# Rescheduling of the expert loop's last pairs: weight prefetch order, early hidden transposes and drains, PSUM bank remapping for the final spread, and one token tile's stored rows added on TensorE

A Trainium2 kernel in raw Bass, reviewed for correctness before it was run.

## The reference

~~~python
import jax, jax.numpy as jnp
from jax import lax
import numpy as np
D_MODEL = 1024
BATCH = 1
SEQ = 512
DEPTH = 1
N_HEADS = 8
HEAD_DIM = 64
ATTN_WIDTH = N_HEADS * HEAD_DIM
MOBA_BLOCK = 256
MOBA_TOPK = 3
Q_CHUNK = 128
POOL_WINDOWS = (2, 4, 8, 16)
N_POOL_GROUPS = len(POOL_WINDOWS)
POOL_WIDTH = D_MODEL // 2
POOL_GROUP_IN = POOL_WIDTH // N_POOL_GROUPS
POOL_GROUP_OUT = D_MODEL // N_POOL_GROUPS
N_BRANCHES = 2
IN_PROJ_WIDTH = 3 * ATTN_WIDTH + POOL_WIDTH + N_BRANCHES * D_MODEL
N_EXPERT_GROUPS = 4
EXPERTS_PER_GROUP = 8
N_EXPERTS = N_EXPERT_GROUPS * EXPERTS_PER_GROUP
TOP_K_INNER = 2
EXPERT_HIDDEN = 256
N_ADA = 6
EPS = 1e-6
kernel_name = "hybrid_moba_pool_hiermoe_adaln"
def rmsnorm(x, g):
    xf = x.astype(jnp.float32)
    xf = xf * lax.rsqrt(jnp.mean(xf * xf, axis=-1, keepdims=True) + EPS)
    return (xf * g.astype(jnp.float32)).astype(x.dtype)
def modulate(h, shift, scale):
    return h * (1.0 + scale[:, None, :]) + shift[:, None, :]
def moba_attention(q, k, v):
    B, H, S, Dh = q.shape
    nb = -(-S // MOBA_BLOCK)
    pad = nb * MOBA_BLOCK - S
    k_pad = jnp.pad(k, ((0, 0), (0, 0), (0, pad), (0, 0)))
    v_pad = jnp.pad(v, ((0, 0), (0, 0), (0, pad), (0, 0)))
    k_blocks = k_pad.reshape(B, H, nb, MOBA_BLOCK, Dh)
    v_blocks = v_pad.reshape(B, H, nb, MOBA_BLOCK, Dh)
    k_mean = jnp.mean(k_blocks, axis=3)
    n_sel = min(MOBA_TOPK, max(nb - 1, 1))
    scale = HEAD_DIM ** -0.5
    n_chunks = S // Q_CHUNK
    b_ix = jnp.arange(B)[:, None, None, None]
    h_ix = jnp.arange(H)[None, :, None, None]
    block_ids = jnp.arange(nb)
    def one_chunk(ci):
        q0 = ci * Q_CHUNK
        qc = lax.dynamic_slice_in_dim(q, q0, Q_CHUNK, axis=2)
        own = q0 // MOBA_BLOCK
        q_pos = q0 + jnp.arange(Q_CHUNK)
        gate = jnp.einsum('bhqd,bhnd->bhqn', qc, k_mean).astype(jnp.float32)
        gate = jnp.where((block_ids < own)[None, None, None, :], gate, -jnp.inf)
        g_val, idx = lax.top_k(gate, n_sel)
        valid = jnp.isfinite(g_val)
        k_g = k_blocks[b_ix, h_ix, idx]
        v_g = v_blocks[b_ix, h_ix, idx]
        s_sel = jnp.einsum('bhqd,bhqksd->bhqks', qc, k_g).astype(jnp.float32) * scale
        s_sel = jnp.where(valid[..., None], s_sel, -jnp.inf)
        k_own = lax.dynamic_slice_in_dim(k_pad, own * MOBA_BLOCK, MOBA_BLOCK, axis=2)
        v_own = lax.dynamic_slice_in_dim(v_pad, own * MOBA_BLOCK, MOBA_BLOCK, axis=2)
        k_pos = own * MOBA_BLOCK + jnp.arange(MOBA_BLOCK)
        s_own = jnp.einsum('bhqd,bhsd->bhqs', qc, k_own).astype(jnp.float32) * scale
        s_own = jnp.where((k_pos[None, :] <= q_pos[:, None])[None, None], s_own, -jnp.inf)
        s_all = jnp.concatenate([s_sel.reshape(B, H, Q_CHUNK, n_sel * MOBA_BLOCK), s_own], axis=-1)
        p = jax.nn.softmax(s_all, axis=-1)
        p_sel = p[..., :n_sel * MOBA_BLOCK].reshape(B, H, Q_CHUNK, n_sel, MOBA_BLOCK).astype(v.dtype)
        p_own = p[..., n_sel * MOBA_BLOCK:].astype(v.dtype)
        return (jnp.einsum('bhqks,bhqksd->bhqd', p_sel, v_g)
                + jnp.einsum('bhqs,bhsd->bhqd', p_own, v_own))
    out = lax.map(one_chunk, jnp.arange(n_chunks))
    return out.transpose(1, 2, 0, 3, 4).reshape(B, H, S, Dh)
def pool_branch(p, w_pool, pool_scale):
    B, S, _ = p.shape
    pf = p.astype(jnp.float32).reshape(B, S, N_POOL_GROUPS, POOL_GROUP_IN)
    pos = jnp.arange(S)
    outs = []
    for gi, w in enumerate(POOL_WINDOWS):
        xg = pf[:, :, gi]
        cs = jnp.cumsum(xg, axis=1)
        lag = jnp.pad(cs, ((0, 0), (w, 0), (0, 0)))[:, :S]
        cnt = jnp.minimum(pos + 1, w).astype(jnp.float32)[None, :, None]
        outs.append((cs - lag) / cnt - xg)
    pooled = jnp.stack(outs, axis=2).astype(p.dtype)
    y = jnp.einsum('bsgc,gco->bsgo', pooled, w_pool).reshape(B, S, D_MODEL)
    return y * pool_scale
def hier_moe(h, w_router_g, b_router_g, w_router_e, b_router_e, w1, w3, w2):
    B, S, D = h.shape
    T = B * S
    t = h.reshape(T, D)
    g_logits = (t @ w_router_g).astype(jnp.float32) + b_router_g
    g_prob = jax.nn.softmax(g_logits, axis=-1)
    g_top, g_idx = lax.top_k(g_prob, 1)
    e_logits = ((t @ w_router_e).astype(jnp.float32) + b_router_e).reshape(T, N_EXPERT_GROUPS, EXPERTS_PER_GROUP)
    e_in = jnp.take_along_axis(e_logits, g_idx[:, :, None], axis=1)[:, 0]
    e_top, e_idx = lax.top_k(e_in, TOP_K_INNER)
    e_w = jax.nn.softmax(e_top, axis=-1) * g_top
    expert_id = g_idx * EXPERTS_PER_GROUP + e_idx
    combine = jnp.einsum('tk,tke->te', e_w, jax.nn.one_hot(expert_id, N_EXPERTS, dtype=jnp.float32))
    combine = combine.reshape(T, N_EXPERT_GROUPS, EXPERTS_PER_GROUP).astype(h.dtype)
    out = jnp.zeros((T, D), dtype=h.dtype)
    for g in range(N_EXPERT_GROUPS):
        a = jnp.einsum('td,edf->tef', t, w1[g])
        b = jnp.einsum('td,edf->tef', t, w3[g])
        hid = jax.nn.silu(a) * b * combine[:, g, :, None]
        out = out + jnp.einsum('tef,efd->td', hid, w2[g])
    return out.reshape(B, S, D)
def setup_inputs(seed: int = 0) -> dict:
    key = jax.random.key(seed)
    ks = jax.random.split(key, 24)
    f32 = jnp.float32
    L, D = DEPTH, D_MODEL
    def nrm(k, shape, s):
        return jax.random.normal(k, shape, f32) * s
    return {
        "x": nrm(ks[0], (BATCH, SEQ, D), 1.0),
        "c": nrm(ks[1], (BATCH, D), 1.0),
        "w_ada": nrm(ks[2], (L, D, N_ADA * D), 0.5 * D ** -0.5),
        "b_ada": nrm(ks[3], (L, N_ADA * D), 0.01),
        "norm1": 1.0 + nrm(ks[4], (L, D), 0.05),
        "w_in": nrm(ks[5], (L, D, IN_PROJ_WIDTH), D ** -0.5),
        "q_norm": 1.0 + nrm(ks[6], (L, HEAD_DIM), 0.05),
        "k_norm": 1.0 + nrm(ks[7], (L, HEAD_DIM), 0.05),
        "w_attn_up": nrm(ks[8], (L, ATTN_WIDTH, D), ATTN_WIDTH ** -0.5),
        "w_pool": nrm(ks[9], (L, N_POOL_GROUPS, POOL_GROUP_IN, POOL_GROUP_OUT), POOL_GROUP_IN ** -0.5),
        "pool_scale": 1.0 + nrm(ks[10], (L, D), 0.1),
        "w_out": nrm(ks[11], (L, D, D), D ** -0.5),
        "norm2": 1.0 + nrm(ks[12], (L, D), 0.05),
        "w_router_g": nrm(ks[13], (L, D, N_EXPERT_GROUPS), D ** -0.5),
        "b_router_g": nrm(ks[14], (L, N_EXPERT_GROUPS), 0.01),
        "w_router_e": nrm(ks[15], (L, D, N_EXPERTS), D ** -0.5),
        "b_router_e": nrm(ks[16], (L, N_EXPERTS), 0.01),
        "w1": nrm(ks[17], (L, N_EXPERT_GROUPS, EXPERTS_PER_GROUP, D, EXPERT_HIDDEN), D ** -0.5),
        "w3": nrm(ks[18], (L, N_EXPERT_GROUPS, EXPERTS_PER_GROUP, D, EXPERT_HIDDEN), D ** -0.5),
        "w2": nrm(ks[19], (L, N_EXPERT_GROUPS, EXPERTS_PER_GROUP, EXPERT_HIDDEN, D), EXPERT_HIDDEN ** -0.5),
    }
def reference(x, c, w_ada, b_ada, norm1, w_in, q_norm, k_norm, w_attn_up, w_pool, pool_scale,
              w_out, norm2, w_router_g, b_router_g, w_router_e, b_router_e, w1, w3, w2):
    B, S, D = x.shape
    c_act = jax.nn.silu(c)
    splits = [ATTN_WIDTH, 2 * ATTN_WIDTH, 3 * ATTN_WIDTH, 3 * ATTN_WIDTH + POOL_WIDTH,
              3 * ATTN_WIDTH + POOL_WIDTH + D_MODEL]
    for l in range(DEPTH):
        mod = c_act @ w_ada[l] + b_ada[l]
        sh1, sc1, g1, sh2, sc2, g2 = jnp.split(mod, N_ADA, axis=-1)
        h = modulate(rmsnorm(x, norm1[l]), sh1, sc1)
        z = h @ w_in[l]
        q, k, v, p_in, ga, gp = jnp.split(z, splits, axis=-1)
        q = rmsnorm(q.reshape(B, S, N_HEADS, HEAD_DIM), q_norm[l]).transpose(0, 2, 1, 3)
        k = rmsnorm(k.reshape(B, S, N_HEADS, HEAD_DIM), k_norm[l]).transpose(0, 2, 1, 3)
        v = v.reshape(B, S, N_HEADS, HEAD_DIM).transpose(0, 2, 1, 3)
        attn = moba_attention(q, k, v).transpose(0, 2, 1, 3).reshape(B, S, ATTN_WIDTH)
        branch_a = attn @ w_attn_up[l]
        branch_p = pool_branch(p_in, w_pool[l], pool_scale[l])
        merged = jax.nn.sigmoid(ga) * branch_a + jax.nn.sigmoid(gp) * branch_p
        x = x + g1[:, None, :] * (merged @ w_out[l])
        h = modulate(rmsnorm(x, norm2[l]), sh2, sc2)
        x = x + g2[:, None, :] * hier_moe(h, w_router_g[l], b_router_g[l], w_router_e[l], b_router_e[l],
                                          w1[l], w3[l], w2[l])
    return x
_drawn_inputs = setup_inputs
def setup_inputs(seed=0):
    import zlib
    import numpy as np
    out = dict(_drawn_inputs(seed))
    spreads = {}
    factors = {'b_ada': 4.5,
     'norm1': 5.324,
     'q_norm': 8.0,
     'k_norm': 8.0,
     'pool_scale': 3.319,
     'norm2': 3.939,
     'b_router_g': 8.0,
     'b_router_e': 8.0}
    for name, (base, spread) in spreads.items():
        noise = np.random.default_rng([zlib.crc32(name.encode()), seed]).standard_normal(out[name].shape)
        drawn = base * np.exp(spread * noise) if base else spread * noise
        out[name] = __import__('jax').numpy.asarray(drawn.astype(out[name].dtype))
    for name, factor in factors.items():
        out[name] = (out[name] * factor).astype(out[name].dtype)
    return out
~~~

## The kernel before

This version passed the check below.

Parts that the change does not touch are left out, as marked.

~~~python
from contextlib import ExitStack
import concourse.bass as bass
from concourse import mybir
F32 = mybir.dt.float32
F32R = mybir.dt.float32r
BF16 = mybir.dt.bfloat16
I32 = mybir.dt.int32
ALU = mybir.AluOpType
ACT = mybir.ActivationFunctionType
AX = mybir.AxisListType
P = 128
T, D = 512, 1024
TT, KT = T // P, D // P
HEADS, HD = 8, 64
AW = HEADS * HD
HP = AW // P
PW = D // 2
WINDOWS = (2, 4, 8, 16)
NG, EPG = 4, 8
E = NG * EPG
F = 256
FT = F // P
SLOTS = 64
PAIRS = E // 2
MAXB = 2 * T // SLOTS
EPS = 1e-6
NEG = -1e30
CH = 512
RING = 6
RING2 = 8
OUT_OF_BOUNDS = 4096
LAST = 2
STORED = PAIRS - LAST
def hybrid_trunk(nc, x, c, w_ada, b_ada, norm1, w_in, q_norm, k_norm, w_attn_up, w_pool, pool_scale, w_out,
                 norm2, w_router_g, b_router_g, w_router_e, b_router_e, w1, w3, w2, out):
    x_v = x.rearrange("b (t p) d -> (b t) p d", p=P)
    out_v = out.rearrange("b (t p) d -> (b t) p d", p=P)
    ada_v = w_ada.rearrange("l (p k) n -> (l p) k n", k=KT)
    bada_v = b_ada.rearrange("l (j p k) -> (l p) j k", k=KT, p=P)
    win_v = w_in.rearrange("l (k p) n -> (l p) k n", p=P)
# ... lines 41 to 45 left out
    xn2_d = nc.dram_tensor("xn2_scratch", (T, D), F32).ap()
    mod_d = nc.dram_tensor("mod_scratch", (2, D), F32).ap()
    y_d = nc.dram_tensor("y_scratch", (2 * T, D), F32).ap()
    y2_d = nc.dram_tensor("y_overflow", (2 * T, D), F32).ap()
    ctx = ExitStack()
    with ctx:
        def sb(name, shape, dt=F32):
            return ctx.enter_context(nc.sbuf_tensor(name, shape, dt))
        def sem(name):
            return ctx.enter_context(nc.semaphore(name))
        bank = ctx.enter_context(nc.psum_tensor("bank", [P, 8, CH], F32))
        xs = sb("xs", [P, TT, D])
        hT_at = nc.sbuf_base
        hT = sb("hT", [P, KT, T])
# ... lines 60 to 65 left out
        ROUTE = 3 * TT * E + 4 * E + 2 * TT
# ... lines 67 to 118 left out
        def w_out_high(h, k):
            if h == 0:
                return oH0[:, k, :]
            return oH1a[:, k, :] if k < KT // 2 else oH1b[:, k - KT // 2, :]
        def carve(base, start, *shape):
            n = 1
            for s in shape:
# ... lines 126 to 131 left out
        AR = arena[:, :]
        OU = late[:, 0:8192]
        MG = late[:, 8192:12288]
        mergedT = MG.rearrange("p (k t) -> p k t", k=KT)
        slot = [carve(AR, 0, 4096), OU[:, 0:4096], OU[:, 4096:8192], carve(AR, 4096, 4096),
                carve(AR, 18432, 4096)]
        qT = carve(AR, 8192, HP, T)
        kT = carve(AR, 10240, HP, T)
        vt = carve(AR, 12288, TT, AW)
        pT = carve(AR, 14336, 4, T)
        attnT = carve(AR, 16384, HP, T)
        sg = carve(AR, 18432, KT, T)
        qn = carve(AR, 22528, 2, AW)
        PT = carve(AR, 22528, 2, 2, TT, P)
        pw = sg[:, 2:4, :].rearrange("p a (b n) -> p (a b) n", b=2)
        ptmp = [sg[:, 4, :], sg[:, 5, :]]
        zeros = sg[:, 6, :]
        rows = [acc[:, v, 0:CH] for v in range(2)]
        sqbuf = probs[:, 0, 0, :]
        xn = MG.rearrange("p (t d) -> p t d", t=TT)
        xn2 = hT[:, :, :].rearrange("p a b -> p (a b)").rearrange("p (t d) -> p t d", t=TT)
        h2T = probs[:, :, :, :].rearrange("p a b c -> p (a b c)").rearrange("p (u k t) -> p u k t", u=2, k=KT)
        IDX_GROUPS = [range(0, 2), range(2, 4), range(4, PAIRS)]
        idx_bank = lambda g: bank[:, (4, 5, 7)[g], 192:]
        LASTW = TT * PAIRS
        first_bank = lambda k: bank[:, (0, 1, 3, 6)[k // 2], P * (k % 2):P * (k % 2 + 1)]
        HT = hT[:, :, :].rearrange("p a b -> p (a b)")
        PR = probs[:, :, :, :].rearrange("p a b c -> p (a b c)")
        xg = [HT[:, 0:D], HT[:, D:2 * D]]
        xgT = [carve(HT, 3072, KT, P), carve(HT, 2048, KT, P)]
        xg_of = lambda q: PR[:, D:2 * D] if q == 1 else xg[q % 2]
        xgT_of = lambda q: carve(PR, 0, KT, P) if q == 0 else xgT[q % 2]
        place0 = carve(g1b[:, :], 0, TT, 2, SLOTS)
        place = []
        for qs, starts in zip(IDX_GROUPS, ([g1b[:, 512 + 128 * t:] for t in range(TT)],
                                           [HT[:, 128 * t:] for t in range(TT)],
                                           [acc[:, 1, :], HT[:, 3072:], g1b[:, :], PR[:, 0:]])):
            e_ = 2 * len(qs)
            place.append([b[:, 0:e_ * SLOTS // 2].bitcast(BF16).rearrange("p (e s) -> p e s", e=e_) for b in starts])
        c32 = carve(PR, 1024, KT, 32)
        vecs = PR[0:32, 1280:1280 + P]
        halves = xv[:, 6:8]
        mod_rows = route[:, 0:CH]
        mod_cols = cols[:, 10:12, :]
        absb = carve(PR, 0, 2, CH)
        hs = [carve(g1b[:, :], 768, F), carve(g1b[:, :], 512, F)]
        hidT = carve(g1b[:, :], 0, 2, FT, P)
        th = carve(g1b[:, :], 0, 2, FT, SLOTS)
        sl = carve(g1b[:, :], 256, 2, FT, SLOTS)
        hid = carve(g1b[:, :], 512, 2, FT, SLOTS)
        iota_s = iotas[:, 0:SLOTS]
        iota_e = iotas[:, 64:64 + E]
        iota_g = iotas[:, 96:96 + NG]
        iota_b = iotas[:, 100:100 + MAXB]
        ring = [AR[:, 6144 * s:6144 * (s + 1)] for s in range(4)] + [late[:, 0:6144], late[:, 6144:12288]]
        w13 = [carve(r, 2048 if s == 1 else 0, 2, KT, F) for s, r in enumerate(ring)]
        w2s = [[r[:, a + D * ft:a + D * (ft + 1)] for ft in range(FT)]
               for r, a in [(r, 0 if s == 1 else 4096) for s, r in enumerate(ring)] + [(extra, 0)]]
        w2s.append([extra[:, 2 * D:3 * D], PR[:, 0:D]])
        yg = carve(AR, 12288, TT, 2, D)
        yHL = nc.alloc_sbuf_tensor_at("y_parts", [P, LAST, 2, D], F32R, offset=arena_at + 4 * 20480)
        spreadT = nc.alloc_sbuf_tensor_at("slot_to_token", [P, LAST, TT, P], F32R, offset=hT_at + 4 * 1024)
        iota_t = HT[:, 0:T]
        sm = ones[:, :]
        cws, toks = sm[:, 0:LAST], sm[:, LAST:2 * LAST]
        cwe, cwr = (sm[:, a:a + TT * 2 * LAST].rearrange("p (t e) -> p t e", t=TT) for a in (4, 20))
        cparts = sm[:, 36:60].bitcast(BF16).rearrange("p (t e c) -> p t e c", t=TT, c=3)
        RT = acc[:, :, :].rearrange("p a b -> p (a b)")
        def worker(base, size):
            used = [0]
            def take(*shape):
                n = 1
                for k in shape:
                    n *= k
                used[0] += n
                assert used[0] <= size
                return carve(base, used[0] - n, *shape)
            return take
        work = worker(RT, 2 * D)
# ... lines 211 to 213 left out
        maskm = work(TT * E // 2).bitcast(BF16).rearrange("p (t e) -> p t e", t=TT)
        sums = work(TT * PAIRS * 2).bitcast(BF16).rearrange("p (t q c) -> p t q c", t=TT, q=PAIRS)
        tokg = work(PAIRS)
        work = worker(route[:, :], ROUTE)
        oh1, oh2, rk = (work(TT, E) for _ in range(3))
# ... lines 219 to 225 left out
        CHUNKS = [("ada", 1, 0), ("ada", 1, 1), ("ada", 0, 0), ("ada", 0, 1), ("in", 0), ("in", 1), ("ada", 2, 0),
# ... lines 227 to 229 left out
        SLOT = [0, 1, 2, 3, 0, 1, 2, 4, 0, 2, 4, 1, 0, 0, 1, 1, 0, 0, 1, 1, 0, 1, 2]
        at = {k: n for n, k in enumerate(CHUNKS)}
        ADA_NOW = CHUNKS[:4]
        ADA = [k for k in CHUNKS[4:] if k[0] == "ada"]
        IN = [k for k in CHUNKS if k[0] == "in"]
        UNITS = 4 * len(IN)
        U_K, U_V, U_P, U_GP, U_GA = 4, 8, 12, 16, 24
# ... lines 237 to 240 left out
        STEPS = HP * TT
# ... lines 242 to 371 left out
        SMALL, LATE = 8, 6
        def overflow_count(eng):
            eng.wait_ge(xtab_ready, 1)
            return eng.value_load(xtab[0:1, MAXB:MAXB + 1], min_val=0, max_val=MAXB)
        def overflow_blocks(eng, n, body, before=None, after=None):
            with eng.If(n > 0):
                if before:
# ... lines 379 to 381 left out
                if after:
                    after()
        def all_pairs(step, before_last=None, near_end=None):
            for q in range(PAIRS):
                if q == PAIRS - RING // 2 and before_last:
# ... lines 387 to 392 left out
        SIDE = ([("g1", 0), ("g1", 1), ("cols", 1)] + [("B", m) for m in range(KT)]
                + [("cols", 0), ("g2", 0), ("g2", 1)] + [("A", m) for m in range(KT)])
        side_no = {k: n for n, k in enumerate(SIDE)}
        FIRST_A = side_no[("A", 0)]
# ... lines 397 to 407 left out
        def _(sp):
            sp.dma_start(cols[:, C_, :], c.rearrange("b (p k) -> (b p) k", k=KT)).then_inc(c_loaded, 16)
            for n, k in enumerate(CHUNKS):
                if n == 1:
                    for t in range(TT):
                        sp.dma_start(xs[:, t, :], x_v[t]).then_inc(x_loaded[t], 16)
                if n >= 4:
                    before = [m for m in range(n) if SLOT[m] == SLOT[n]]
# ... lines 416 to 458 left out
            def load2(e, fts=range(FT)):
                s = e % RING2
                if s < RING2 - 1:
                    if s < RING:
                        dst = ring[s][:, 0:2 * D] if s == 1 else ring[s][:, 4096:4096 + 2 * D]
                    else:
                        dst = extra[:, 0:2 * D]
                    sp.dma_start(dst, w2_v[e]).then_inc(w2_loaded[s], 16)
                else:
                    for ft in fts:
                        sp.dma_start(w2s[s][ft], w2_v[e][:, D * ft:D * (ft + 1)]).then_inc(w2_loaded[s], 16)
            def load_pair(e):
                sp.wait_ge(ab_done, e // 2 + 1 - RING // 2)
                for j in range(2):
                    load13(e + j, (e + j) % RING)
                load2_pair(e)
            def load2_pair(e):
                sp.wait_ge(y_done, e // 2 + 1 - RING2 // 2)
                for j in range(2):
                    load2(e + j)
            load13(0, 0)
            load2(0)
            load13(3, 3)
            load2(3)
            sp.wait_ge(yo_done, TT)
# ... lines 484 to 497 left out
            load2(5)
            for q in range(2):
                for half in range(2):
                    sp.wait_ge(*((ab_done, q + 1) if half else (ab_half, q + 1)))
                    for s in (2 * q, 2 * q + 1):
                        load13_half(RING + s, s, half)
            sp.wait_ge(idx_psum, len(IDX_GROUPS))
            load2(7, range(1, FT))
            load2_pair(RING2)
            for e in range(RING + 4, E, 2):
                load_pair(e)
            def overflow(b):
                e = sp.value_load(xtab[0:1, bass.ds(b, 1)], min_val=0, max_val=E - 1)
                for src, dst in ((w1_v, w13[0][:, 0].rearrange("p k f -> p (k f)")),
                                 (w3_v, w13[0][:, 1].rearrange("p k f -> p (k f)")),
                                 (w2_v, ring[0][:, 4096:4096 + 2 * D])):
                    sp.dma_start(dst, src[bass.ds(e, 1)].rearrange("o p n -> (o p) n")).then_inc(x_loaded_w, 16)
                sp.wait_ge(x_y, b + 1)
                sp.sem_inc(x_turns, 1)
            def rows_of(table, done):
                for t in range(TT):
                    sp.dma_start(yg[:, t], table[2 * P * t:2 * P * (t + 1), :].rearrange("(p j) d -> p j d", j=2)
                                 ).then_inc(done[t], 16)
            def overflow_zeros():
                sp.wait_ge(x_zeros, 1)
                sp.dma_start(y2_d.rearrange("(p n) d -> p n d", p=P),
                             ysb[1].unsqueeze(1).broadcast_to([P, 2 * T // P, D])).then_inc(y2_zeroed, 16)
            def overflow_rows():
                sp.wait_ge(x_all_stored, 1)
                for t in range(TT):
                    sp.dma_start(yg[:, t], y2_d[2 * P * t:2 * P * (t + 1), :].rearrange("(p j) d -> p j d", j=2)
                                 ).then_inc(y2_loaded, 16)
                sp.wait_ge(x_added, TT)
            for i in range(3):
                sp.wait_ge(y_stored[i], 16 * len(range(i, STORED, 3)))
            rows_of(y_d, yg_loaded)
            n_over = overflow_count(sp)
            sp.wait_ge(y_done, PAIRS)
            overflow_blocks(sp, n_over, overflow, overflow_zeros, overflow_rows)
            for n in range(2 * TT):
                t, w = n % TT, slice(CH * (n // TT), CH * (n // TT + 1))
                sp.wait_ge(out_ready, n + 1)
                sp.dma_start(out_v[t][:, w], xs[:, t, w]).then_inc(out_stored, 16)
            sp.wait_ge(out_stored, 16 * 2 * TT)
        @block.tensor
        def _(pe):
# ... lines 544 to 546 left out
            def x_transposes(ks, t):
                for k in ks:
                    last = nc.tensor.transpose(bank[:, k, P * t:P * (t + 1)],
                                               xn[:, t, P * k:P * (k + 1)], ident[:, :])
                last.then_inc(xT_ready, 1)
            def unit_half(u, h):
                ch = IN[u // 4]
                w = slot[slot_of(ch)].rearrange("p (k n) -> p k n", k=KT)
                if h == 0:
                    if u >= U_P:
                        pe.wait_ge(wL_ready, u - U_P + 1)
                    elif u == 0:
                        chunk_here(ch)
                    if u >= 2:
# ... lines 561 to 700 left out
            pe.wait_ge(small_loaded, 16 * SMALL)
            mm(bank[:, 6, 16:48], vecs, ident[0:32, 0:32], start=True, stop=True).then_inc(vecs_ready, 1)
            ada_rows(0, 1)
            ada_columns(0)
# ... lines 705 to 760 left out
            def router(t):
# ... lines 762 to 764 left out
                for k in range(KT):
                    mm(o, h2T[:, t % 2, k, :], wr[:, k, :], start=k == 0, stop=False)
                mm(o, ones[0:1, :], br[:, :], start=False, stop=True).then_inc(logits_ready, 1)
            def project_first():
                for t in range(2):
# ... lines 770 to 813 left out
            last.then_inc(rank_ready, 1)
            def slot_sums(g, pairs=None):
                pe.wait_ge(place_ready, g + 1)
                for q in pairs or IDX_GROUPS[g]:
# ... lines 818 to 833 left out
            def first_rows(ks):
                for k in ks:
# ... lines 836 to 838 left out
                    if k % 2 == 1:
                        last.then_inc(xt_ready if k == KT - 1 else x0_done, 1)
            def gather_transposes(q):
                pe.wait_ge(xg_loaded[q % 2], 16 * ((q + 1) // 2))
                pe.wait_ge(xgT_ready, X0 + q)
# ... lines 844 to 848 left out
            def gate_up(q):
                slots = [(2 * q + x) % RING for x in range(2)]
                if q in (RING // 2, RING // 2 + 1):
                    pe.wait_ge(w13_first[q - RING // 2], 64)
                for s in slots:
                    pe.wait_ge(w13_loaded[s], 32 * (2 * q // RING + 1))
                if q >= 1:
                    pe.wait_ge(xgT_ready, X0 + q + 1)
# ... lines 857 to 859 left out
                for k in range(KT):
                    if q == 0 and k == KT // 2:
                        first_rows(range(KT // 2, KT))
                        pe.wait_ge(xgT_act, 1)
                    if q == 0 and k < KT // 2:
                        pe.wait_ge(xgT_ready, k + 1)
                    for x, s in enumerate(slots):
                        last = mm(bank[SLOTS * x:SLOTS * (x + 1), 2 + q % 2, :].rearrange("p (w f) -> p w f", w=2),
                                  xgT_of(q)[:, k, SLOTS * x:SLOTS * (x + 1)], w13[s][:, :, k, :],
                                  start=k == 0, stop=k == KT - 1)
                    if q < 2 and k == KT // 2 - 1:
                        last.then_inc(ab_half, 1)
                    if q == 0 and k == KT - 3:
                        gather_transposes(1)
                    if q == 0 and k == KT - 2:
                        slot_sums(1)
                    if q == 1 and k >= KT - 3:
                        n = 4 * (k - KT + 3)
                        slot_sums(2, IDX_GROUPS[2][n:n + 4])
                    if q >= 1 and k == (KT - 1 if q == 1 else 3):
                        hidden_transposes(q - 1)
                last.then_inc(ab_done, 1)
            def hidden_transposes(q):
                pe.wait_ge(hs_ready, q + 1)
                if q >= 2:
                    pe.wait_ge(hid_ready, q - 1)
                for ft in range(FT):
                    last = nc.tensor.transpose(bank[:, 4 + q % 2, P * ft:P * (ft + 1)], hs[q % 2][:, ft:F:FT],
                                               ident[:, :])
                last.then_inc(hT_done, 1)
            def down(q):
                pe.wait_ge(hid_ready, q + 1)
                if q == 0:
                    pe.wait_ge(sidx_ready, len(IDX_GROUPS))
                slots2 = [(2 * q + x) % RING2 for x in range(2)]
                for s in slots2:
                    pe.wait_ge(w2_loaded[s], (16 if s < RING2 - 1 else 32) * (2 * q // RING2 + 1))
                if q >= 1:
                    pe.wait_ge(y_drained, q)
                for h in range(2):
                    for ft in range(FT):
                        for x, s in enumerate(slots2):
                            last = mm(bank[SLOTS * x:SLOTS * (x + 1), 6 + h, :],
                                      hidT[:, q % 2, ft, SLOTS * x:SLOTS * (x + 1)],
                                      w2s[s][ft][:, CH * h:CH * (h + 1)], start=ft == 0, stop=ft == FT - 1)
                    if h == 0 and q == PAIRS - 1:
                        last.then_inc(y_half, 1)
                last.then_inc(y_done, 1)
            def step(q):
                gate_up(q)
                if 1 <= q < PAIRS - 1:
                    gather_transposes(q + 1)
                if q >= 1:
                    down(q - 1)
            def spread(q, n):
                i, t, w = q - STORED, n % TT, slice(CH * (n // TT), CH * (n // TT + 1))
                for part in range(2):
                    last = mm(bank[:, n, :], spreadT[:, i, t, :], yHL[:, i, part, w],
                              start=i == 0 and part == 0, stop=i == LAST - 1 and part == 1)
                if i == LAST - 1:
                    last.then_inc(spread_done, 1)
            counts = []
            keep_warm(1, 5)
            pe.wait_ge(place0_ready, 1)
            first_rows(range(2))
            slot_sums(0)
            first_rows(range(2, KT // 2))
            all_pairs(step, near_end=lambda: counts.append(overflow_count(pe)))
            hidden_transposes(PAIRS - 1)
            down(PAIRS - 1)
            pe.wait_ge(spreadT_ready, 1)
            pe.wait_ge(yL_ready, 1)
            for n in range(6):
                spread(STORED, n)
            for h in range(2):
                pe.wait_ge(y_last, h + 1)
                spread(STORED, 6 + h)
                pe.wait_ge(yL_ready, 2 + h)
                for n in range(TT * h, TT * (h + 1)):
                    spread(PAIRS - 1, n)
            def overflow(b):
                pe.wait_ge(x_place, b + 1)
                for n in range(2 * TT):
                    mm(bank[0:SLOTS, 0, 0:2], xplace[:, n, :], tokc[:, n % TT, :],
# ... lines 944 to 949 left out
                for k in range(KT):
                    last = nc.tensor.transpose(bank[:, k // 4, P * (k % 4):P * (k % 4 + 1)],
                                               xg[0][:, P * k:P * (k + 1)], ident[:, :])
                last.then_inc(x_rowsT, 1)
                pe.wait_ge(x_in, b + 1)
# ... lines 955 to 974 left out
        def _(act):
# ... lines 976 to 986 left out
            for t in range(TT):
                act.wait_ge(x_loaded[t], 16)
                sc.activation(xn[:, t, :], xs[:, t, :], ACT.Square, accum_out=st[:, t:t + 1]).then_inc(x_sq, 1)
            for k in range(1, KT, 2):
                act.wait_ge(ab1_ready, 2)
# ... lines 992 to 1098 left out
            HIGHS = [range(0, 1), range(1, 3), range(3, 5), range(5, 7), range(7, 8)]
# ... lines 1100 to 1133 left out
            sc.activation(edif, edif, ACT.Exp).then_inc(exp_out, 1)
            def modulate_gathered(q):
                if q >= 1:
                    act.wait_ge(xt_ready, q + 1)
                if q >= 2:
                    act.wait_ge(ab_done, q - 1)
                for k in range(KT // 2, KT):
                    if q == 0 and k == KT - 4:
                        act.wait_ge(x0_done, 3)
                    if q == 0 and k == KT - 2:
                        act.wait_ge(xt_ready, 1)
                    src = bank[:, 1, P * (k % 4):P * (k % 4 + 1)] if q else first_bank(k)
# ... lines 1146 to 1148 left out
            def hidden_tanh(q):
# ... lines 1150 to 1152 left out
                sc.activation(hs[q % 2], bank[:, 2 + q % 2, 0:F], ACT.Tanh, scale=0.5).then_inc(th_ready, 1)
            def hidden_copy(q):
                act.wait_ge(hT_done, q + 1)
                if q >= 2:
                    act.wait_ge(y_done, q - 1)
                sc.copy(hidT[:, q % 2].rearrange("p f s -> p (f s)"),
                        bank[:, 4 + q % 2, 0:FT * P]).then_inc(hid_ready, 1)
            def step(q):
                if q == 0:
                    modulate_gathered(1)
                else:
                    hidden_copy(q - 1)
                hidden_tanh(q)
                if 1 <= q < PAIRS - 1:
                    modulate_gathered(q + 1)
            def y_high(i, h):
                w = slice(CH * h, CH * (h + 1))
                act.wait_ge(*((y_drained, STORED + 1) if i == 0 else (y_last, h + 1)))
                sc.copy(yHL[:, i, 0, w], ysb[(STORED + i) % 3][:, w]).then_inc(yH_ready, 1)
            counts = []
            def near_end():
                counts.append(overflow_count(act))
                for h in range(2):
                    y_high(0, h)
            act.wait_ge(yo_drained, 2 * TT)
            modulate_gathered(0)
            all_pairs(step)
            hidden_copy(PAIRS - 1)
            near_end()
            for h in range(2):
                y_high(1, h)
            def overflow(b):
                act.wait_ge(x_ab, b + 1)
                sc.copy(absb[:, 0, :], bank[:, 2, :]).then_inc(x_ab_drained, 1)
                act.wait_ge(x_st, b + 1)
                sc.activation(th[:, 0].rearrange("p f s -> p (f s)"), bank[:, 4, 0:FT * SLOTS],
                              ACT.Tanh, scale=0.5).then_inc(x_th, 1)
            overflow_blocks(act, counts[0], overflow)
        @block.vector
        def _(dve):
# ... lines 1193 to 1198 left out
            def ada(i, steps=range(4)):
                k = ADA[i]
                part, half = k[1], k[2]
                b = {2: 0, 3: 1, 4: 0, 5: 1}[part]
                w = slot[slot_of(k)].rearrange("p (k n) -> p k n", k=4)
                if steps[0] == 0:
                    dve.wait_ge(slot_loaded[slot_of(k)], 16 * turn_of(k))
                    if half == 0 and part == 4:
                        dve.wait_ge(side_done, 2)
                    if half == 0 and part == 5:
                        dve.wait_ge(side_done, side_no[("cols", 1)] + 1)
                for kk in steps:
# ... lines 1211 to 1232 left out
            for t in range(TT):
                v.tensor_scalar(xn[:, t, :], xs[:, t, :], st[:, 12 + t:13 + t], None, ALU.mult).then_inc(xn_ready, 1)
            dve.wait_ge(small_loaded, 16 * SMALL)
            link(v.tensor_scalar(qkg[:, 0:1], qkg[:, 0:1], HD ** -0.5, None, ALU.mult))
            def norm_cols(src, nrow, dst, jb_scale, jb_shift, done):
                link(v.tensor_tensor(dst[:, 1, :], src[:, 8:16], cols[:, BA + jb_shift, :], ALU.add))
                link(v.tensor_tensor(dst[:, 0, :], src[:, 0:8], cols[:, BA + jb_scale, :], ALU.add))
                v.scalar_tensor_tensor(out=dst[:, 0, :], in0=dst[:, 0, :], scalar=1.0, in1=cols[:, nrow, :],
                                       op0=ALU.add, op1=ALU.mult).then_inc(done, 1)
            dve.wait_ge(vecs_ready, 1)
            v.tensor_copy(cols[:, N1, :], bank[:, 6, 16:24])
# ... lines 1244 to 1346 left out
            ADA_STEPS = {1: (0, early), 3: (0, later), 4: (1, early), 5: (1, later), 7: (2, early)}
            ADA_AT = {8: [(2, later), (3, early)], 9: [(3, later)], 10: [(4, early)], 11: [(4, later)], 16: [(5, early)],
# ... lines 1349 to 1405 left out
            def residual(t, h):
# ... lines 1407 to 1412 left out
                link(v.tensor_tensor(tmp, bank[:, n % 2, :], g1b[:, w], ALU.mult))
                v.tensor_tensor(xs[:, t, w], tmp, xs[:, t, w], ALU.add).then_inc(yo_drained, 1)
            def modulate(t):
                dve.wait_ge(h2T_psum, t + 1)
# ... lines 1417 to 1473 left out
            v.tensor_tensor(place0, rm[:, :, 0:2].unsqueeze(3).broadcast_to([P, TT, 2, SLOTS]),
                            iota_s.unsqueeze(1).unsqueeze(1).broadcast_to([P, TT, 2, SLOTS]),
                            ALU.is_equal).then_inc(place0_ready, 1)
            def one_hot(g, ts):
                qs = IDX_GROUPS[g]
                es, n = slice(2 * qs[0], 2 * qs[-1] + 2), 2 * len(qs)
# ... lines 1480 to 1518 left out
            indices(0)
            def modulate_gathered(q):
                if q >= 1:
                    dve.wait_ge(xt_ready, q + 1)
# ... lines 1523 to 1532 left out
            def hidden(q):
# ... lines 1534 to 1537 left out
                v.scalar_tensor_tensor(out=hs[b], in0=hs[b], scalar=0.5, in1=bank[:, 2 + b, F:2 * F],
                                       op0=ALU.mult, op1=ALU.mult).then_inc(hs_ready, 1)
            def drain_y(q):
                dve.wait_ge(y_done, q + 1)
                if q >= 3:
# ... lines 1543 to 1547 left out
            def drain_last(i, halves_=range(2)):
                q = STORED + i
                dve.wait_ge(y_stored[q % 3], 16 * (q // 3))
                for h in halves_:
                    w = slice(CH * h, CH * (h + 1))
                    if q == PAIRS - 1 and h == 0:
                        dve.wait_ge(y_half, 1)
                    else:
# ... lines 1556 to 1562 left out
            def y_low(i, h):
                w = slice(CH * h, CH * (h + 1))
                dve.wait_ge(yH_ready, 2 * i + h + 1)
                last = v.tensor_tensor(yHL[:, i, 1, w], ysb[(STORED + i) % 3][:, w], yHL[:, i, 0, w].bitcast(F32),
                                       ALU.subtract)
                if i == 1 or h == 1:
                    last.then_inc(yL_ready, 1)
            def add_stored(t):
                for j in range(2):
                    last = v.scalar_tensor_tensor(out=xs[:, t, :], in0=yg[:, t, j, :], scalar=cw[:, j, t:t + 1],
                                                  in1=xs[:, t, :], op0=ALU.mult, op1=ALU.add)
                    link(last)
                return last
            counts = []
            def near_end():
                counts.append(overflow_count(dve))
                dve.wait_ge(tok_iota, 1)
                for i in range(LAST):
                    last = v.tensor_scalar(spreadT[:, i].rearrange("p t q -> p (t q)"), iota_t, toks[:, i:i + 1], None,
                                           ALU.is_equal)
                last.then_inc(spreadT_ready, 1)
            def step(q):
                if q == 1:
                    indices(2)
                    weights_by_slot()
                hidden(q)
                if q == PAIRS - 1:
                    drain_last(0)
                    for h in range(2):
                        y_low(0, h)
                if 1 <= q < PAIRS - 1:
                    modulate_gathered(q + 1)
                    drain_y(q - 1)
            modulate_gathered(0)
            one_hot(2, range(1))
            dve.wait_ge(exp_out, 1)
            link(v.tensor_reduce(gsum, gexp, AX.X, ALU.add))
            link(v.reciprocal(gsum, gsum))
            dve.wait_ge(exp_out, 2)
            link(v.tensor_scalar(best1, edif, 1.0, None, ALU.add))
            link(v.reciprocal(best1, best1))
            link(v.tensor_tensor(cw[:, 0, :], best1, gsum, ALU.mult))
            link(v.tensor_tensor(cw[:, 1, :], cw[:, 0, :], edif, ALU.mult))
            weights_of_last()
            dve.wait_ge(xt_ready, 1)
            dve.wait_ge(xn2_stored, 16 * TT)
            one_hot(1, range(TT))
            modulate_gathered(1)
            indices(1)
            one_hot(2, range(1, 3))
            dve.wait_ge(ab_done, 1)
            one_hot(2, range(3, TT))
            def overflow_counts():
                link(v.tensor_scalar(nx[0], cnt, float(SLOTS), None, ALU.is_gt))
                for m in range(2, T // SLOTS):
                    link(v.scalar_tensor_tensor(out=nx[0], in0=cnt, scalar=float(SLOTS * m), in1=nx[0],
# ... lines 1619 to 1627 left out
                for h in range(2):
                    half = incl[:, E // 2 * h:E // 2 * (h + 1)]
                    S = [P, E // 2, MAXB]
                    link(v.tensor_tensor(xcmp, bc(half, S, 2), iota_b.unsqueeze(1).broadcast_to(S), ALU.is_le))
                    link(v.tensor_reduce(xsum[:, h, :], xcmp.rearrange("p e b -> p b e"), AX.X, ALU.add))
                link(v.tensor_tensor(xsum[:, 0, :], xsum[:, 0, :], xsum[:, 1, :], ALU.add))
                link(v.tensor_scalar(xsum[:, 0, :], xsum[:, 0, :], float(E - 1), None, ALU.min))
                v.tensor_copy(xtab[:, 0:MAXB], xsum[:, 0, :])
                link(v.tensor_copy(xtab[:, MAXB:MAXB + 1], incl[:, E - 1:E]))
# ... lines 1637 to 1643 left out
                link(v.tensor_tensor(cnt, cnt, e64, ALU.subtract))
                link(v.tensor_scalar(xem, rk, float(SLOTS), None, ALU.is_ge))
                link(v.tensor_tensor(xem, xem, cnt.unsqueeze(1).broadcast_to(S32), ALU.mult))
                link(v.tensor_tensor(rk, rk, e64.unsqueeze(1).broadcast_to(S32), ALU.add))
                link(v.tensor_tensor(rk, rk, xem, ALU.add))
                for j, oh in enumerate((oh1, oh2)):
                    link(v.tensor_tensor(xem, rk, oh, ALU.mult))
                    link(v.tensor_reduce(posf[:, j, :], xem, AX.X, ALU.add))
            all_pairs(step, overflow_counts, near_end)
            for h in range(2):
                drain_last(1, range(h, h + 1))
            for h in range(2):
                y_low(1, h)
            for n in range(2 * TT):
                t, w = n % TT, slice(CH * (n // TT), CH * (n // TT + 1))
                if n < TT:
                    dve.wait_ge(yg_loaded[t], 16)
                    add_stored(t)
                dve.wait_ge(spread_done, n + 1)
                v.tensor_tensor(xs[:, t, w], bank[:, n, :], xs[:, t, w], ALU.add).then_inc(out_ready, 1)
            def overflow(b):
                v.tensor_scalar(xrel[:, :], posf.rearrange("p j t -> p (j t)"), xbase[:, :], None,
                                ALU.subtract).then_inc(x_steps, 1)
                dve.wait_ge(x_steps, 8 * b + 1)
                v.tensor_tensor(xplace, bc(xrel[:, :], [P, 2 * TT, SLOTS], 2),
                                iota_s.unsqueeze(1).broadcast_to([P, 2 * TT, SLOTS]), ALU.is_equal).then_inc(x_place, 1)
                v.tensor_scalar(xbase[:, :], xbase[:, :], float(SLOTS), None, ALU.add).then_inc(x_steps, 1)
                dve.wait_ge(x_steps, 8 * b + 2)
                dve.wait_ge(x_idx_psum, b + 1)
# ... lines 1673 to 1710 left out
            def overflow_rows():
                dve.wait_ge(out_ready, 2 * TT)
                dve.wait_ge(y2_loaded, 16 * TT)
                for t in range(TT):
# ... lines 1715 to 1718 left out
        def _(pool):
# ... lines 1720 to 1808 left out
            for t in range(TT):
                pool.wait_ge(x_var, t + 2)
                g.tensor_tensor(st[:, 44 + t:45 + t], st[:, 40 + t:41 + t], nhalf[:, 0:1],
                                ALU.pow).then_inc(x_rstd, 1)
            def gather(dst, ix, done):
                pool.indirect_dma_start(out=dst, out_offset=None, in_=xn2_d,
                                        in_offset=bass.IndirectOffsetOnAxis(ap=ix, axis=0),
                                        bounds_check=T - 1, oob_is_err=False).then_inc(done, 16)
            def scatter(src, ix, done, table=y_d):
                pool.indirect_dma_start(out=table, out_offset=bass.IndirectOffsetOnAxis(ap=ix, axis=0), in_=src,
                                        in_offset=None, bounds_check=2 * T - 1, oob_is_err=False).then_inc(done, 16)
            pool.wait_ge(xn2_stored, 16 * TT)
            for q in range(1, STORED + 5):
# ... lines 1822 to 1834 left out
                if q == PAIRS - 1:
                    pool.wait_ge(xt_ready, PAIRS - 1)
                    g.iota(iota_t, pattern=[[1, T]], base=0, channel_multiplier=0,
                           allow_small_or_imprecise_dtypes=True).then_inc(tok_iota, 1)
# ... lines 1839 to 1852 left out
_INS = ['x', 'c', 'w_ada', 'b_ada', 'norm1', 'w_in', 'q_norm', 'k_norm', 'w_attn_up', 'w_pool', 'pool_scale',
        'w_out', 'norm2', 'w_router_g', 'b_router_g', 'w_router_e', 'b_router_e', 'w1', 'w3', 'w2']
def kernel(**inputs):
# ... lines 1856 to 1862 left out
    for name in _INS:
        a = _np.ascontiguousarray(inputs[name])
        arrays[f"in_{name}_dram"] = a
        args.append(nc.dram_tensor(f"in_{name}_dram", a.shape, _mybir.dt.from_np(a.dtype), kind="ExternalInput").ap())
    args.append(nc.dram_tensor("out_0_dram", (1, T, D), F32, kind="ExternalOutput").ap())
# ... lines 1868 to 1871 left out
~~~

## The change

The change shortens the tail of the expert pipeline. From the middle of the loop it prefetches gate/up weights one pair ahead of the down weights, and it finishes pairs 13 and 14 earlier so that their copies, drains and high/low splits overlap pair 15. The spread of pair 14 starts before pair 15's down projection, using PSUM banks that are already free. VectorE also sheds work: token tile 0's stored rows are added by matmuls against diagonal weight matrices, and tiles 1 and 2 are added earlier.

~~~diff
--- before.py
+++ after.py
@@ -27,8 +27,10 @@
 NEG = -1e30
 CH = 512
 RING = 6
 RING2 = 8
+MIDDLE = 14
+TAIL = E - 4
 OUT_OF_BOUNDS = 4096
 LAST = 2
 STORED = PAIRS - LAST
 def hybrid_trunk(nc, x, c, w_ada, b_ada, norm1, w_in, q_norm, k_norm, w_attn_up, w_pool, pool_scale, w_out,
@@ -153,8 +155,10 @@
         h2T = probs[:, :, :, :].rearrange("p a b c -> p (a b c)").rearrange("p (u k t) -> p u k t", u=2, k=KT)
         IDX_GROUPS = [range(0, 2), range(2, 4), range(4, PAIRS)]
         idx_bank = lambda g: bank[:, (4, 5, 7)[g], 192:]
         LASTW = TT * PAIRS
+        EARLY_ROWS = range(1, 3)
+        SPREAD_BANK = [2, 4, 0, 1, 3, 5, 6, 7]
         first_bank = lambda k: bank[:, (0, 1, 3, 6)[k // 2], P * (k % 2):P * (k % 2 + 1)]
         HT = hT[:, :, :].rearrange("p a b -> p (a b)")
         PR = probs[:, :, :, :].rearrange("p a b c -> p (a b c)")
         xg = [HT[:, 0:D], HT[:, D:2 * D]]
@@ -191,8 +195,9 @@
         yg = carve(AR, 12288, TT, 2, D)
         yHL = nc.alloc_sbuf_tensor_at("y_parts", [P, LAST, 2, D], F32R, offset=arena_at + 4 * 20480)
         spreadT = nc.alloc_sbuf_tensor_at("slot_to_token", [P, LAST, TT, P], F32R, offset=hT_at + 4 * 1024)
         iota_t = HT[:, 0:T]
+        diagT = carve(HT, T, 2, P)
         sm = ones[:, :]
         cws, toks = sm[:, 0:LAST], sm[:, LAST:2 * LAST]
         cwe, cwr = (sm[:, a:a + TT * 2 * LAST].rearrange("p (t e) -> p t e", t=TT) for a in (4, 20))
         cparts = sm[:, 36:60].bitcast(BF16).rearrange("p (t e c) -> p t e c", t=TT, c=3)
@@ -466,13 +471,12 @@
                     sp.dma_start(dst, w2_v[e]).then_inc(w2_loaded[s], 16)
                 else:
                     for ft in fts:
                         sp.dma_start(w2s[s][ft], w2_v[e][:, D * ft:D * (ft + 1)]).then_inc(w2_loaded[s], 16)
-            def load_pair(e):
+            def load13_pair(e):
                 sp.wait_ge(ab_done, e // 2 + 1 - RING // 2)
                 for j in range(2):
                     load13(e + j, (e + j) % RING)
-                load2_pair(e)
             def load2_pair(e):
                 sp.wait_ge(y_done, e // 2 + 1 - RING2 // 2)
                 for j in range(2):
                     load2(e + j)
@@ -503,22 +507,30 @@
                         load13_half(RING + s, s, half)
             sp.wait_ge(idx_psum, len(IDX_GROUPS))
             load2(7, range(1, FT))
             load2_pair(RING2)
-            for e in range(RING + 4, E, 2):
-                load_pair(e)
+            for e in range(RING + 4, MIDDLE, 2):
+                load13_pair(e)
+                load2_pair(e)
+            for e in range(MIDDLE, TAIL, 2):
+                load13_pair(e)
+                load2_pair(e - 2)
+            load2_pair(TAIL - 2)
+            for e in range(TAIL, E, 2):
+                load13_pair(e)
+                load2_pair(e)
             def overflow(b):
                 e = sp.value_load(xtab[0:1, bass.ds(b, 1)], min_val=0, max_val=E - 1)
                 for src, dst in ((w1_v, w13[0][:, 0].rearrange("p k f -> p (k f)")),
                                  (w3_v, w13[0][:, 1].rearrange("p k f -> p (k f)")),
                                  (w2_v, ring[0][:, 4096:4096 + 2 * D])):
                     sp.dma_start(dst, src[bass.ds(e, 1)].rearrange("o p n -> (o p) n")).then_inc(x_loaded_w, 16)
                 sp.wait_ge(x_y, b + 1)
                 sp.sem_inc(x_turns, 1)
-            def rows_of(table, done):
-                for t in range(TT):
-                    sp.dma_start(yg[:, t], table[2 * P * t:2 * P * (t + 1), :].rearrange("(p j) d -> p j d", j=2)
-                                 ).then_inc(done[t], 16)
+            def rows_of(ts):
+                for t in ts:
+                    sp.dma_start(yg[:, t], y_d[2 * P * t:2 * P * (t + 1), :].rearrange("(p j) d -> p j d", j=2)
+                                 ).then_inc(yg_loaded[t], 16)
             def overflow_zeros():
                 sp.wait_ge(x_zeros, 1)
                 sp.dma_start(y2_d.rearrange("(p n) d -> p n d", p=P),
                              ysb[1].unsqueeze(1).broadcast_to([P, 2 * T // P, D])).then_inc(y2_zeroed, 16)
@@ -529,9 +541,9 @@
                                  ).then_inc(y2_loaded, 16)
                 sp.wait_ge(x_added, TT)
             for i in range(3):
                 sp.wait_ge(y_stored[i], 16 * len(range(i, STORED, 3)))
-            rows_of(y_d, yg_loaded)
+            rows_of(range(TT))
             n_over = overflow_count(sp)
             sp.wait_ge(y_done, PAIRS)
             overflow_blocks(sp, n_over, overflow, overflow_zeros, overflow_rows)
             for n in range(2 * TT):
@@ -875,9 +887,9 @@
                         slot_sums(1)
                     if q == 1 and k >= KT - 3:
                         n = 4 * (k - KT + 3)
                         slot_sums(2, IDX_GROUPS[2][n:n + 4])
-                    if q >= 1 and k == (KT - 1 if q == 1 else 3):
+                    if 1 <= q < END and k == (KT - 1 if q == 1 else 3):
                         hidden_transposes(q - 1)
                 last.then_inc(ab_done, 1)
             def hidden_transposes(q):
                 pe.wait_ge(hs_ready, q + 1)
@@ -886,9 +898,9 @@
                 for ft in range(FT):
                     last = nc.tensor.transpose(bank[:, 4 + q % 2, P * ft:P * (ft + 1)], hs[q % 2][:, ft:F:FT],
                                                ident[:, :])
                 last.then_inc(hT_done, 1)
-            def down(q):
+            def down(q, between=None):
                 pe.wait_ge(hid_ready, q + 1)
                 if q == 0:
                     pe.wait_ge(sidx_ready, len(IDX_GROUPS))
                 slots2 = [(2 * q + x) % RING2 for x in range(2)]
@@ -903,19 +915,27 @@
                                       hidT[:, q % 2, ft, SLOTS * x:SLOTS * (x + 1)],
                                       w2s[s][ft][:, CH * h:CH * (h + 1)], start=ft == 0, stop=ft == FT - 1)
                     if h == 0 and q == PAIRS - 1:
                         last.then_inc(y_half, 1)
+                    if h == 0 and between is not None:
+                        hidden_transposes(between)
                 last.then_inc(y_done, 1)
+            END = PAIRS - 2
             def step(q):
                 gate_up(q)
-                if 1 <= q < PAIRS - 1:
+                if 1 <= q < END:
                     gather_transposes(q + 1)
-                if q >= 1:
-                    down(q - 1)
+                    down(q - 1, q if q == END - 1 else None)
+                if q == END - 1:
+                    gather_transposes(PAIRS - 1)
+                    down(q)
+                if q == END:
+                    hidden_transposes(q)
+                    down(q)
             def spread(q, n):
                 i, t, w = q - STORED, n % TT, slice(CH * (n // TT), CH * (n // TT + 1))
                 for part in range(2):
-                    last = mm(bank[:, n, :], spreadT[:, i, t, :], yHL[:, i, part, w],
+                    last = mm(bank[:, SPREAD_BANK[n], :], spreadT[:, i, t, :], yHL[:, i, part, w],
                               start=i == 0 and part == 0, stop=i == LAST - 1 and part == 1)
                 if i == LAST - 1:
                     last.then_inc(spread_done, 1)
             counts = []
@@ -924,14 +944,21 @@
             first_rows(range(2))
             slot_sums(0)
             first_rows(range(2, KT // 2))
             all_pairs(step, near_end=lambda: counts.append(overflow_count(pe)))
-            hidden_transposes(PAIRS - 1)
-            down(PAIRS - 1)
             pe.wait_ge(spreadT_ready, 1)
             pe.wait_ge(yL_ready, 1)
-            for n in range(6):
+            for n in range(4):
                 spread(STORED, n)
+            hidden_transposes(PAIRS - 1)
+            spread(STORED, 4)
+            down(PAIRS - 1)
+            spread(STORED, 5)
+            pe.wait_ge(yg_loaded[0], 16)
+            for n in (0, TT):
+                for j in range(2):
+                    mm(bank[:, SPREAD_BANK[n], :], diagT[:, j, :], yg[:, 0, j, CH * (n // TT):CH * (n // TT + 1)],
+                       start=False, stop=False)
             for h in range(2):
                 pe.wait_ge(y_last, h + 1)
                 spread(STORED, 6 + h)
                 pe.wait_ge(yL_ready, 2 + h)
@@ -1159,13 +1186,19 @@
                         bank[:, 4 + q % 2, 0:FT * P]).then_inc(hid_ready, 1)
             def step(q):
                 if q == 0:
                     modulate_gathered(1)
-                else:
+                elif q < PAIRS - 2:
                     hidden_copy(q - 1)
                 hidden_tanh(q)
-                if 1 <= q < PAIRS - 1:
+                if 1 <= q < PAIRS - 2:
                     modulate_gathered(q + 1)
+                if q == PAIRS - 3:
+                    hidden_copy(q)
+                    modulate_gathered(PAIRS - 1)
+                if q == PAIRS - 2:
+                    hidden_copy(q)
+                    near_end()
             def y_high(i, h):
                 w = slice(CH * h, CH * (h + 1))
                 act.wait_ge(*((y_drained, STORED + 1) if i == 0 else (y_last, h + 1)))
                 sc.copy(yHL[:, i, 0, w], ysb[(STORED + i) % 3][:, w]).then_inc(yH_ready, 1)
@@ -1177,9 +1210,8 @@
             act.wait_ge(yo_drained, 2 * TT)
             modulate_gathered(0)
             all_pairs(step)
             hidden_copy(PAIRS - 1)
-            near_end()
             for h in range(2):
                 y_high(1, h)
             def overflow(b):
                 act.wait_ge(x_ab, b + 1)
@@ -1575,8 +1607,10 @@
                 return last
             counts = []
             def near_end():
                 counts.append(overflow_count(dve))
+                for j in range(2):
+                    v.tensor_scalar(diagT[:, j, :], ident[:, :], cw[:, j, 0:1], None, ALU.mult)
                 dve.wait_ge(tok_iota, 1)
                 for i in range(LAST):
                     last = v.tensor_scalar(spreadT[:, i].rearrange("p t q -> p (t q)"), iota_t, toks[:, i:i + 1], None,
                                            ALU.is_equal)
@@ -1585,15 +1619,22 @@
                 if q == 1:
                     indices(2)
                     weights_by_slot()
                 hidden(q)
-                if q == PAIRS - 1:
+                if 1 <= q < PAIRS - 2:
+                    modulate_gathered(q + 1)
+                    drain_y(q - 1)
+                if q == PAIRS - 3:
+                    modulate_gathered(PAIRS - 1)
+                    drain_y(q)
+                if q == PAIRS - 2:
                     drain_last(0)
                     for h in range(2):
                         y_low(0, h)
-                if 1 <= q < PAIRS - 1:
-                    modulate_gathered(q + 1)
-                    drain_y(q - 1)
+                if q == PAIRS - 1:
+                    for t in EARLY_ROWS:
+                        dve.wait_ge(yg_loaded[t], 16)
+                        add_stored(t)
             modulate_gathered(0)
             one_hot(2, range(1))
             dve.wait_ge(exp_out, 1)
             link(v.tensor_reduce(gsum, gexp, AX.X, ALU.add))
@@ -1655,13 +1696,13 @@
             for h in range(2):
                 y_low(1, h)
             for n in range(2 * TT):
                 t, w = n % TT, slice(CH * (n // TT), CH * (n // TT + 1))
-                if n < TT:
+                if n < TT and t > EARLY_ROWS[-1]:
                     dve.wait_ge(yg_loaded[t], 16)
                     add_stored(t)
                 dve.wait_ge(spread_done, n + 1)
-                v.tensor_tensor(xs[:, t, w], bank[:, n, :], xs[:, t, w], ALU.add).then_inc(out_ready, 1)
+                v.tensor_tensor(xs[:, t, w], bank[:, SPREAD_BANK[n], :], xs[:, t, w], ALU.add).then_inc(out_ready, 1)
             def overflow(b):
                 v.tensor_scalar(xrel[:, :], posf.rearrange("p j t -> p (j t)"), xbase[:, :], None,
                                 ALU.subtract).then_inc(x_steps, 1)
                 dve.wait_ge(x_steps, 8 * b + 1)
~~~

## The check

The check is the build for the chip, then a run in the instruction-level simulator with its race detector on. The run must end, and the outputs must be finite and agree with the reference within bounds. The ways it can end:

A. it passes
B. a data race: two accesses to the same memory (SBUF, PSUM or DRAM) that nothing orders, a PSUM bank conflict among them
C. a semaphore race: a wait that different increments can meet, or an increment or clear that is not ordered with a wait and can change what the wait sees
D. deadlock or hang: instructions wait on each other for ever, whether the build finds the cycle, the simulator stops, or the run times out
E. NaN or inf turns up in an output or on the way
F. wrong values: finite, but they differ from the reference by more than the check allows
G. a read of memory that was never written or still holds another tile's data, or an access out of bounds
H. the build refuses the kernel: no space, an operand or instruction that the hardware rules do not allow, or a check of the builder such as low-precision accumulation
I. the chip stops the program with an error

## The review, before the run

Constants: PAIRS=16, E=32, STORED=14, END=14, MIDDLE=14, TAIL=28, RING=6, RING2=8.

**Down-weight prefetch (least trusted).** `for e in range(RING + 4, MIDDLE, 2)` runs e=10 and 12, and each trip calls `load2_pair(e)`. The next loop begins at e=14 and calls `load2_pair(e - 2)`, which is `load2_pair(12)` again. Experts 12 and 13 are therefore loaded twice, into slots 4 and 5.

- The second call's waits are `ab_done >= 5`, from `load13_pair(14)`, and `y_done >= 3`. Neither shows that the first copy landed, because only PE waits on `w2_loaded[4]`, in `down(6)`. Two DMAs thus write the same `ring[4][:, 4096:6144]` with nothing between them. The Trainium skill's DMA page says that sharing a queue does not order two DMAs.
- Nor do those waits follow `down(6)`, which PE runs in step 7. Its wait is `16 * (12 // 8 + 1) = 32`, which experts 4 and 12 (first copy) already reach. The matmuls can read the slot while the second copy writes it. The bytes are equal, but the accesses are unordered.
- The count on slots 4 and 5 stays 16 too high. Pair 10 waits for 48, which the duplicate supplies, so `down(10)` is not ordered behind the load of experts 20 and 21. Pair 14 waits for 64, which experts 20 and 21 supply. Stale weights are possible in both places.
- With both copies in flight on one semaphore, whether the wait for 32 is also ambiguous is not worked out here. If it is, a semaphore race could be reported instead.

**Other loads.** `load13_pair` covers 10 to 30 once each. `load2_pair` covers 14 to 26 once, then 28 and 30. No SP wait forms a cycle; for example, `load2_pair(30)` needs `y_done >= 12`, which comes from step 12.

**Steps 13 to 15.** PE runs gate_up(13), gather 14, the first half of down(12), hidden transposes 13, the second half, gather 15, down(13). ACT runs copy 12, tanh 13, modulate 14, copy 13, modulate 15. VectorE runs hidden 13, modulate 14, drain 12, modulate 15, drain 13. Each wait is met by earlier work, so there is no deadlock. Step 14 likewise runs transposes, copy, down, `drain_last(0)`, `y_high`, `y_low`.

**PSUM.**
- Spread n=0..3 uses banks 2, 4, 0 and 1. These were released by hs_ready 15, hid_ready 15 and the modulation of pair 15, which gate_up(15) depends on.
- Bank 3 follows hs_ready 16, inside the transposes of pair 15.
- Bank 5 follows hid_ready 16, inside `down(15)`.
- Banks 6 and 7 still follow `y_last`.
- The diagonal matmuls add to banks 2 and 3 after their start matmuls, with `start=False`.
- VectorE reads through the same `SPREAD_BANK` map.

**SBUF.**
- `diagT` is HT[512:768], inside `xg[0]`. VectorE has already passed xt_ready 16, so transposes 14 have read it. PE sees it through `spreadT_ready`, which a later VectorE instruction raises.
- `yHL` lies in ring[3], and `yg` covers ring[2] plus the start of ring[3]. The last users of both slots are experts 26 and 27. Their reads end with down(13), before `yg` is loaded and before `y_high(0)`.

**Values.** The diagonal product gives cw times the stored row. Tile 0 goes to PE, tiles 1 and 2 to step 15, and tile 3 to the final loop, so each is added once. Unscattered `y_d` rows must already be finite, since the passing version read every row.

**Build.** `END` and the ACT `near_end` are bound before their first call. Operand shapes agree.

The duplicated load should be caught when its second write occurs, before a wrong sum reaches the output. If the detector judges semaphores first and finds the wait for 32 ambiguous, that would be reported instead.

A 5%, B 56%, C 26%, D 2%, E 1%, F 7%, G 1%, H 1%, I 1%.

Forecast: B

## The result

The version failed with a data race.

~~~text
RaceCondition: Single-core race (core 0)
WRITE(late) without proper synchronization with prior op WRITE(late) that updates w2_loaded4 to 32, but this WRITE only waited on w2_loaded4 >= 16. Both are SDMA packets (numbered per (queue, engine) ring, over the whole run, in the order their producers registered them): prior is packets on HWDGE queue of SP (qSPDynamicHW) engines 0,1,2,3,4,5,6,7,8,9,10,11,12,13,14,15 (#82 on engine 0); current is packets on HWDGE queue of SP (qSPDynamicHW) engines 0,1,2,3,4,5,6,7,8,9,10,11,12,13,14,15 (#88 on engine 0): same ring (engine 0), but no packet from #82 up to (not including) #88 carries DMB or WB, [cut]
Prior Instruction I-185 :  SP DMACopy wait:S[y_done]>=3 out=[dt.float32@late_set+4096:[[12288, 128], [1, 2048]]] in=[dt.float32@in_w2_dram_set+3145728:[[2048, 128], [1, 2048]]] queue=qSPDynamicHW mode=Copy oob_is_err=True cce_op=AluOpType.bypass single_packet=False ant_dge_precooked=True  update:S[w2_loaded4]+=16
Current Instruction I-193 :  SP DMACopy wait:S[y_done]>=3 out=[dt.float32@late_set+4096:[[12288, 128], [1, 2048]]] in=[dt.float32@in_w2_dram_set+3145728:[[2048, 128], [1, 2048]]] queue=qSPDynamicHW mode=Copy oob_is_err=True cce_op=AluOpType.bypass single_packet=False ant_dge_precooked=True  update:S[w2_loaded4]+=16
~~~

## The repair

A later version passed the same check. Against the failing version:

~~~diff
--- before.py
+++ after.py
@@ -507,19 +507,20 @@
                         load13_half(RING + s, s, half)
             sp.wait_ge(idx_psum, len(IDX_GROUPS))
             load2(7, range(1, FT))
             load2_pair(RING2)
             for e in range(RING + 4, MIDDLE, 2):
                 load13_pair(e)
                 load2_pair(e)
             for e in range(MIDDLE, TAIL, 2):
                 load13_pair(e)
-                load2_pair(e - 2)
+                if e > MIDDLE:
+                    load2_pair(e - 2)
             load2_pair(TAIL - 2)
             for e in range(TAIL, E, 2):
                 load13_pair(e)
                 load2_pair(e)
             def overflow(b):
                 e = sp.value_load(xtab[0:1, bass.ds(b, 1)], min_val=0, max_val=E - 1)
                 for src, dst in ((w1_v, w13[0][:, 0].rearrange("p k f -> p (k f)")),
                                  (w3_v, w13[0][:, 1].rearrange("p k f -> p (k f)")),
                                  (w2_v, ring[0][:, 4096:4096 + 2 * D])):
~~~

## Why

The fault is a hand-over of one iteration between two loops in the SP load schedule. `for e in range(RING + 4, MIDDLE, 2)` runs e = 10 and 12, and each trip calls `load2_pair(e)`. The next loop, `for e in range(MIDDLE, TAIL, 2)`, lags its down weights by one pair with `load2_pair(e - 2)`. Its first trip, e = 14, therefore calls `load2_pair(12)` again. Experts 12 and 13 are fetched twice.

The tool message matches in every number that can be checked:
- **Source.** The source offset 3145728 divided by one expert's 128 × 2048 elements is 12, so both DMAs read expert 12.
- **Destination.** 12 % 8 is 4, and `load2` writes `ring[4][:, 4096:4096 + 2 * D]`, which is `late[:, 4096:6144]`. The message prints `late_set+4096` with runs of 2048.
- **Distance.** Packet numbers #82 and #88 are six apart, which fits the code if each DMA takes one number on engine 0 and each expert has two gate/up loads (`load13` is not printed; `gate_up` waits for 32 per turn). In code order the DMAs are expert 12, expert 13, the four gate/up loads of experts 14 and 15, and then expert 12 again.
- **Prior write.** Expert 4 brought `w2_loaded4` to 16, and the first copy of expert 12 brings it to 32.
- **Current write.** It waits on `S[y_done]>=3`, since 12 // 2 + 1 - 4 = 3. The third increment of `y_done` comes from `down(2)`, which itself waited for `w2_loaded[4]` to reach 16. `load13_pair(14)` adds a wait of `ab_done >= 5`, which still precedes `down(6)`, the first consumer to wait for 32. So the second copy is ordered only after 16.

Two writes to the same bytes can thus be in flight at once, with nothing to order them. The message adds that no packet between them on the ring carries `DMB or WB`.

The repair puts `if e > MIDDLE:` in front of `load2_pair(e - 2)`. The lagged loop then loads 14 to 24. The unchanged `load2_pair(TAIL - 2)` loads 26, and the last loop loads 28 and 30. With 8, 10 and 12 before them, every pair from 8 on is loaded once.

This cures the fault, because the second write no longer exists and no wait was loosened or added to cover it. The counts are right again as well. Slot 4 receives experts 4, 12, 20 and 28, so `w2_loaded[4]` reaches 16, 32, 48 and 64, which is what `down(2)`, `down(6)`, `down(10)` and `down(14)` wait for.

The repair has no other lines, and the repaired version passed. The rest of the change therefore has nothing to do with the failure: the bank map `SPREAD_BANK`, `diagT`, the early drains and the new order of steps 13 to 15.

The run stopped at the first report. It does not show whether the skewed counts would have let `down(10)` or `down(14)` read stale weights in this simulation. It also does not show whether the read in `down(6)` against the second copy, or the same pair of writes for expert 13, would have been reported.

## On a chip

The two racing writes carry the same bytes, so that overlap alone would hardly change a value. By the code's arithmetic, however, the extra 16 on slots 4 and 5 lets `down(10)` pass its wait for 48 before experts 20 and 21 have landed, and `down(14)` pass its wait for 64 early in the same way, so stale weights and a wrong sum are possible on a chip (not run). This rests on the code and on the Trainium skill's page "DMA: Bandwidth & Descriptors", which says that DMAs on one queue are not ordered and that only the completion semaphore's full count shows the data has landed.

## The review in hindsight

The review named the fault and its letter. The deciding step was to write out the trips on both sides of the loop boundary: the first loop "runs e=10 and 12", and the next "begins at e=14 and calls `load2_pair(e - 2)`, which is `load2_pair(12)` again". It then worked out what the second call's waits prove, `ab_done >= 5` and `y_done >= 3`, and saw that neither shows the first copy landed. The tool printed the same `y_done` wait, the same 2048 columns of `late` and the same lack of ordering.

It also carried the semaphore forward and found slots 4 and 5 running 16 too high, so that pairs 10 and 14 could be released by the wrong load. No run above tests that part, but the arithmetic follows from the wait in `down`.

It kept a sizeable chance for a semaphore race because it left open whether the wait for 32 is ambiguous. The detector reported the overlapping writes first, as the review expected. The suspicions it closed about banks, SBUF reuse and step order are borne out by the repaired version, which keeps all those lines and passes.

## What to carry to other kernels

When a prefetch loop is split so that one of its streams lags the others, list the indices each stream issues across every boundary and check that each appears exactly once. A duplicate load is not harmless because the bytes are equal: it is a second write that needs its own ordering, and it leaves the slot's completion count ahead for every later trip. For each slot, add up the increments over all trips and compare the total with the last wait. Two DMAs on the same queue are not ordered by being there where the second touches bytes that the first writes; a wait for the first's full semaphore count before the second is issued orders them.
